# A change to a kernel

A Trainium2 kernel in Tile. Each change is traced through the code before it is run; then its result is given, and at the end why.

## The reference

~~~python
import math
import jax, jax.numpy as jnp
from jax import lax
import numpy as np
D_MODEL = 1024
BATCH = 1
SEQ = 256
DEPTH = 2
N_MIXERS = 2
N_HEADS = 16
HEAD_DIM = D_MODEL // N_HEADS
FOX_Q_BLOCK = 128
MOBA_BLOCK = 256
MOBA_TOP_K = 3
MOBA_Q_CHUNK = 32
REL_BUCKETS = 32
REL_MAX_DIST = 128
D_FF = ((8 * D_MODEL // 3 + 255) // 256) * 256
PLE_DIM = 256
RMS_EPS = 1e-6
N_FOX = (DEPTH + 1) // 2
N_MOBA = DEPTH // 2
kernel_name = "hybrid_fox_moba_t5bias_swiglu_ple"
def _rmsnorm(x, g):
    x32 = x.astype(jnp.float32)
    y = x32 * lax.rsqrt(jnp.mean(x32 * x32, axis=-1, keepdims=True) + RMS_EPS)
    return (y * g.astype(jnp.float32)).astype(x.dtype)
def _heads(t):
    b, s, _ = t.shape
    return t.reshape(b, s, N_HEADS, HEAD_DIM).transpose(0, 2, 1, 3)
def _merge_heads(o):
    b, h, s, d = o.shape
    return o.transpose(0, 2, 1, 3).reshape(b, s, h * d)
def _t5_bucket(rel):
    n = jnp.maximum(rel, 0)
    max_exact = REL_BUCKETS // 2
    nf = jnp.maximum(n, 1).astype(jnp.float32)
    large = max_exact + (jnp.log(nf / max_exact) / math.log(REL_MAX_DIST / max_exact)
                         * (REL_BUCKETS - max_exact)).astype(jnp.int32)
    large = jnp.minimum(large, REL_BUCKETS - 1)
    return jnp.where(n < max_exact, n, large)
def _fox_attention(q, k, v, log_f):
    b, h, s, d = q.shape
    nb = s // FOX_Q_BLOCK
    scale = HEAD_DIM ** -0.5
    c = jnp.cumsum(log_f, axis=-1)
    qb = q.reshape(b, h, nb, FOX_Q_BLOCK, d).transpose(2, 0, 1, 3, 4)
    cqb = c.reshape(b, h, nb, FOX_Q_BLOCK).transpose(2, 0, 1, 3)
    key_pos = jnp.arange(s)
    def block(args):
        qblk, cq, j = args
        t = j * FOX_Q_BLOCK + jnp.arange(FOX_Q_BLOCK)
        logits = jnp.einsum('bhqd,bhkd->bhqk', qblk, k).astype(jnp.float32) * scale
        logits = logits + cq[..., None] - c[:, :, None, :]
        logits = jnp.where(key_pos[None, :] <= t[:, None], logits, -jnp.inf)
        probs = jax.nn.softmax(logits, axis=-1).astype(v.dtype)
        return jnp.einsum('bhqk,bhkd->bhqd', probs, v)
    out = lax.map(block, (qb, cqb, jnp.arange(nb)))
    return out.transpose(1, 2, 0, 3, 4).reshape(b, h, s, d)
def _moba_attention(q, k, v, rel_table):
    b, h, s, d = q.shape
    scale = HEAD_DIM ** -0.5
    nblk = -(-s // MOBA_BLOCK)
    pad = nblk * MOBA_BLOCK - s
    kp = jnp.pad(k, ((0, 0), (0, 0), (0, pad), (0, 0)))
    vp = jnp.pad(v, ((0, 0), (0, 0), (0, pad), (0, 0)))
    kb = kp.reshape(b, h, nblk, MOBA_BLOCK, d)
    vb = vp.reshape(b, h, nblk, MOBA_BLOCK, d)
    kmean = jnp.mean(kb.astype(jnp.float32), axis=3).astype(q.dtype)
    n_sel = min(MOBA_TOP_K, nblk)
    n_chunks = s // MOBA_Q_CHUNK
    qc = q.reshape(b, h, n_chunks, MOBA_Q_CHUNK, d).transpose(2, 0, 1, 3, 4)
    table_ht = rel_table.T.astype(jnp.float32)
    bi = jnp.arange(b)[:, None, None, None]
    hi = jnp.arange(h)[None, :, None, None]
    hi5 = jnp.arange(h)[None, :, None, None, None]
    blk_ids = jnp.arange(nblk)
    in_blk = jnp.arange(MOBA_BLOCK)
    def chunk(args):
        qblk, ci = args
        t = ci * MOBA_Q_CHUNK + jnp.arange(MOBA_Q_CHUNK)
        own = (ci * MOBA_Q_CHUNK) // MOBA_BLOCK
        gate = jnp.einsum('bhqd,bhnd->bhqn', qblk, kmean).astype(jnp.float32)
        gate = jnp.where(blk_ids < own, gate, -jnp.inf)
        _, idx = lax.top_k(gate, n_sel)
        sel_valid = idx < own
        kg = kb[bi, hi, idx]
        vg = vb[bi, hi, idx]
        s_g = jnp.einsum('bhqd,bhqnkd->bhqnk', qblk, kg).astype(jnp.float32) * scale
        pos_g = idx[..., None] * MOBA_BLOCK + in_blk
        rel_g = t[None, None, :, None, None] - pos_g
        s_g = s_g + table_ht[hi5, _t5_bucket(rel_g)]
        s_g = jnp.where(sel_valid[..., None], s_g, -jnp.inf)
        ko = lax.dynamic_slice_in_dim(kp, own * MOBA_BLOCK, MOBA_BLOCK, axis=2)
        vo = lax.dynamic_slice_in_dim(vp, own * MOBA_BLOCK, MOBA_BLOCK, axis=2)
        s_o = jnp.einsum('bhqd,bhkd->bhqk', qblk, ko).astype(jnp.float32) * scale
        rel_o = t[:, None] - (own * MOBA_BLOCK + in_blk)[None, :]
        s_o = s_o + table_ht[:, _t5_bucket(rel_o)][None]
        s_o = jnp.where(rel_o >= 0, s_o, -jnp.inf)
        logits = jnp.concatenate(
            [s_g.reshape(b, h, MOBA_Q_CHUNK, n_sel * MOBA_BLOCK), s_o], axis=-1)
        probs = jax.nn.softmax(logits, axis=-1).astype(v.dtype)
        p_g = probs[..., :n_sel * MOBA_BLOCK].reshape(b, h, MOBA_Q_CHUNK, n_sel, MOBA_BLOCK)
        p_o = probs[..., n_sel * MOBA_BLOCK:]
        return (jnp.einsum('bhqnk,bhqnkd->bhqd', p_g, vg)
                + jnp.einsum('bhqk,bhkd->bhqd', p_o, vo))
    out = lax.map(chunk, (qc, jnp.arange(n_chunks)))
    return out.transpose(1, 2, 0, 3, 4).reshape(b, h, s, d)
def setup_inputs(seed: int = 0) -> dict:
    key = jax.random.key(seed)
    ks = jax.random.split(key, 20)
    f32 = jnp.float32
    D, H = D_MODEL, N_HEADS
    res_scale = (2.0 * DEPTH) ** -0.5
    def nrm(k, shape, scale):
        return jax.random.normal(k, shape, f32) * scale
    return {
        "x": nrm(ks[0], (BATCH, SEQ, D), 1.0),
        "p": nrm(ks[1], (DEPTH, BATCH, SEQ, PLE_DIM), 1.0),
        "attn_norm_g": 1.0 + nrm(ks[2], (DEPTH, D), 0.02),
        "fox_w_in": nrm(ks[3], (N_FOX, D, 3 * D + H), D ** -0.5),
        "fox_b_f": 2.0 + nrm(ks[4], (N_FOX, H), 0.5),
        "fox_w_o": nrm(ks[5], (N_FOX, D, D), D ** -0.5 * res_scale),
        "moba_w_in": nrm(ks[6], (N_MOBA, D, 3 * D), D ** -0.5),
        "moba_w_o": nrm(ks[7], (N_MOBA, D, D), D ** -0.5 * res_scale),
        "rel_bias_table": nrm(ks[8], (REL_BUCKETS, H), 0.5),
        "ffn_norm_g": 1.0 + nrm(ks[9], (DEPTH, D), 0.02),
        "ffn_w_in": nrm(ks[10], (DEPTH, D, 2 * D_FF), D ** -0.5),
        "ffn_w_out": nrm(ks[11], (DEPTH, D_FF, D), D_FF ** -0.5 * res_scale),
        "ple_norm_g": 1.0 + nrm(ks[12], (DEPTH, D), 0.02),
        "ple_w_gate": nrm(ks[13], (DEPTH, D, D), D ** -0.5),
        "ple_w_up": nrm(ks[14], (DEPTH, PLE_DIM, D), PLE_DIM ** -0.5 * res_scale),
        "final_norm_g": 1.0 + nrm(ks[15], (D,), 0.02),
    }
def reference(x, p, attn_norm_g, fox_w_in, fox_b_f, fox_w_o, moba_w_in, moba_w_o, rel_bias_table,
              ffn_norm_g, ffn_w_in, ffn_w_out, ple_norm_g, ple_w_gate, ple_w_up, final_norm_g):
    D = D_MODEL
    h = x
    for i in range(DEPTH):
        u = _rmsnorm(h, attn_norm_g[i])
        j = i // N_MIXERS
        if i % N_MIXERS == 0:
            proj = u @ fox_w_in[j]
            q, k, v = _heads(proj[..., :D]), _heads(proj[..., D:2 * D]), _heads(proj[..., 2 * D:3 * D])
            f_logit = proj[..., 3 * D:].astype(jnp.float32) + fox_b_f[j].astype(jnp.float32)
            log_f = jax.nn.log_sigmoid(f_logit).transpose(0, 2, 1)
            o = _fox_attention(q, k, v, log_f)
            h = h + _merge_heads(o) @ fox_w_o[j]
        else:
            proj = u @ moba_w_in[j]
            q, k, v = _heads(proj[..., :D]), _heads(proj[..., D:2 * D]), _heads(proj[..., 2 * D:])
            o = _moba_attention(q, k, v, rel_bias_table)
            h = h + _merge_heads(o) @ moba_w_o[j]
        u = _rmsnorm(h, ffn_norm_g[i])
        gu = u @ ffn_w_in[i]
        h = h + (jax.nn.silu(gu[..., :D_FF]) * gu[..., D_FF:]) @ ffn_w_out[i]
        gate = jax.nn.sigmoid(_rmsnorm(h, ple_norm_g[i]) @ ple_w_gate[i])
        h = h + gate * (p[i] @ ple_w_up[i])
    return _rmsnorm(h, final_norm_g)
_drawn_inputs = setup_inputs
def setup_inputs(seed=0):
    import zlib
    import numpy as np
    out = dict(_drawn_inputs(seed))
    spreads = {}
    factors = {'attn_norm_g': 7.763, 'ffn_norm_g': 5.152, 'ple_norm_g': 8.0, 'final_norm_g': 2.865}
    for name, (base, spread) in spreads.items():
        noise = np.random.default_rng([zlib.crc32(name.encode()), seed]).standard_normal(out[name].shape)
        drawn = base * np.exp(spread * noise) if base else spread * noise
        out[name] = __import__('jax').numpy.asarray(drawn.astype(out[name].dtype))
    for name, factor in factors.items():
        out[name] = (out[name] * factor).astype(out[name].dtype)
    return out
~~~

## The kernel

This version passes the check below. Parts that the changes do not touch are left out, as marked.

~~~python
import math
from contextlib import ExitStack, contextmanager, nullcontext
import numpy as np
import concourse.bass as bass
import concourse.tile as tile
from concourse import mybir
from concourse._compat import with_exitstack
F32 = mybir.dt.float32
F32R = mybir.dt.float32r
BF16 = mybir.dt.bfloat16
AF = mybir.ActivationFunctionType
ALU = mybir.AluOpType
P = 128
S = 256
D = 1024
KT = D // P
H = 16
DH = 64
NP = H // 2
DFF = 2816
FT = DFF // P
DP = 256
EPS = 1e-6
BUCKETS = 32
MAX_DIST = 128
BIG = 1e30
HW = 1024
HC = 512
NCHUNK = 54
WARM = 8
RAW = 7
RVW = 384
LINE = 64
APART = 16
FURTHER = 8
ENTRY = (0, 1)
PARTS = ((None, 0), (None, 1), (None, 2), (None, 3), (0, 4), (1, 4), (0, 6), (1, 6))
BEHIND = (3, 5, 7)
LOOSE = (0, 4)
DIRECT = 5
GAP = LINE - FURTHER
WW = HW + GAP
AHEAD = 48
GX = 64 + S
CON = 9 * LINE
REL = 4 * P + H + 1
ADD = REL + H
LOW = ADD + H
THIRD = LOW + 1
@with_exitstack
def trunk(ctx: ExitStack, tc: tile.TileContext, xg, wx, xr, pt, w, cst, gf, hot, out):
    nc = tc.nc
    one = ctx.enter_context(tc.tile_pool(name="one", bufs=1))
    work = ctx.enter_context(tc.tile_pool(name="work", bufs=2))
    tiny = ctx.enter_context(tc.tile_pool(name="tiny", bufs=2))
    ps = ctx.enter_context(tc.tile_pool(name="ps", bufs=8, space=bass.MemoryType.PSUM))
    dram = ctx.enter_context(tc.tile_pool(name="dram", bufs=1, space=bass.MemoryType.DRAM))
    def bank(name):
        return ps.tile([P, 512], F32, tag="bank", name=name)
    def f32(ap):
        return ap.bitcast(F32)
    mm = nc.tensor.matmul
    def mm3(o, a, b, start, stop, behind=()):
        (ah, al), (bh, bl) = a, b
        mm(o, ah, bh, start=start, stop=False, skip_group_check=True)
        mm(o, ah, bl, start=False, stop=False, skip_group_check=True)
        with ExitStack() as stack:
            for got in behind:
                stack.enter_context(tc.issue_after(got.ins))
            return mm(o, al, bh, start=False, stop=stop, skip_group_check=True)
    first_line = one.tile([P, 32], F32, name="first_line")
# ... lines 72 to 75 left out
    nc.gpsimd.memset(eps, EPS)
    def table(func, after=None):
        nc.scalar.activation(warm, ones if after is None else after, func)
    still = nc.const_aps.tensor(0.0, [P, 1], F32).bitcast(F32R)
# ... lines 80 to 83 left out
    h = one.tile([P, KT, S], F32, name="h")
    gx = one.tile([P, GX], F32, name="gx")
    nc.scalar.dma_start(gx[:, 0:GX - P], xg[:, 0:GX - P])
    gn = gx[:, 0:7 * KT].rearrange("p (n k) -> p n k", k=KT)
    hw = work.tile([P, 3, S + HW], F32, tag="bias", bufs=1, name="hw")
# ... lines 89 to 91 left out
    def half(at=0, entry=0, late=False):
        i = state["next"]
        state["next"] += 1
        if i not in (1, 2):
            raw = work.tile([P, HW + LINE], F32, tag="raw", bufs=RAW, name=f"raw{i}")
        ht, lt = (work.tile([P, HW + 2 * LINE], F32R, tag=n, bufs=6, name=f"{n}{i}") for n in ("whi", "wlo"))
        hi, lo = ht[:, at:at + HW], lt[:, at:at + HW]
        if entry:
            nc.sync.dma_start(raw[:, 0:HW], w[i - 2][:, 0:HW])
            nc.scalar.activation(hi, raw[:, 0:HW], AF.Copy)
            ats = [(at + FURTHER, 0, entry), (at + LINE, entry, HW)]
            for a, c0, c1 in ats:
                nc.vector.tensor_tensor(lt[:, a + c0:a + c1], raw[:, c0:c1], f32(hi[:, c0:c1]), op=ALU.subtract)
            return hi, [lt[:, a + k * P:a + (k + 1) * P] for a, c0, c1 in ats for k in range(c0 // P, c1 // P)]
        if i in (1, 2):
            raw = hw[:, i - 1, S:]
        parts = 2 if i < 2 else 1
        cs = [slice(q * HW // parts, (q + 1) * HW // parts) for q in range(parts)]
        for c in cs:
            if i in (1, 2):
                at = slice(c.start + (S if c.start else 0), c.stop + S)
                nc.sync.dma_start(hw[:, i - 1, at], wx[i - 1][:, at])
            else:
                queue = nc.scalar if i == 0 and c.start else nc.sync
                state["row"] = queue.dma_start(raw[:, c], w[max(i - 2, 0)][:, c])
                if i + c.start == 0:
                    nc.sync.dma_start(gx[:, GX - P:], xg[:, GX - P:])
        if i == 0:
            with tc.issue_after(state["row"].ins):
                table(AF.Abs_reciprocal_sqrt)
        for c in cs:
            if i < 3 and c.start == 0:
                nc.vector.tensor_copy(hi[:, c], raw[:, c])
                with tc.issue_after(state["hi0"].ins) if i else nullcontext():
                    got, low = nm.block(i, hx[i], 1 if i else 2)
            elif i == 0:
                with tc.issue_after(got.ins):
                    state["hi0"] = nc.scalar.activation(hi[:, c], raw[:, c], AF.Copy)
            else:
                state["hi"] = state[f"hi{i}"] = nc.scalar.activation(hi[:, c], raw[:, c], AF.Copy)
            if late:
                nc.gpsimd.tensor_tensor(lo, raw[:, 0:HW], f32(hi), op=ALU.subtract)
                continue
            with tc.issue_after(low.ins) if i == 0 else nullcontext():
                state["low"] = nc.vector.tensor_tensor(lo[:, c], raw[:, c], f32(hi[:, c]), op=ALU.subtract)
        return hi, lo
    def blocks(entry=(), late=False):
        hi, lo = half(APART, len(entry) * P, late)
        return [[t[k] if isinstance(t, list) else t[:, k * P:(k + 1) * P] for k in range(KT)] for t in (hi, lo)]
    def gapped(first=0):
        i = state["next"]
        state["next"] += 1
        raw = work.tile([P, HW + LINE], F32, tag="raw", bufs=RAW, name=f"raw{i}")
        at = slice(APART + FURTHER, APART + FURTHER + WW)
        ht, lt = (work.tile([P, HW + 2 * LINE], F32R, tag=n, bufs=6, name=f"{n}{i}")[:, at] for n in ("whi", "wlo"))
        nc.sync.dma_start(raw[:, 0:WW], w[i - 2])
        nc.scalar.activation(ht, raw[:, 0:WW], AF.Copy)
        state["lo"] = nc.vector.tensor_tensor(lt, raw[:, 0:WW], f32(ht), op=ALU.subtract)
        cs = [bool(n) * GAP + n * P for n in (_entered(first).index(k) for k in range(KT))]
        return [[t[:, c:c + P] for c in cs] for t in (ht, lt)]
    class Norm:
        def __init__(self, n):
            self.n = n
            self.pairs = work.tile([P, KT, 2, S], F32R, tag="act", name=f"g{n}")
            self.hi, self.lo = self.pairs[:, :, 0], self.pairs[:, :, 1]
            self.sum = work.tile([P, 2, S], F32, tag="row", name=f"sum{n}")
            self.parts = [self.sum]
            self.made = []
        def block(self, m, src, parts=1):
            g = gn[:, self.n, m:m + 1]
            cs = [slice(q * S // parts, (q + 1) * S // parts) for q in range(parts)]
            for c in cs:
                got = nc.scalar.activation(self.hi[:, m, c], src[:, c], AF.Copy, scale=g)
            for c in cs:
                low = nc.vector.scalar_tensor_tensor(self.lo[:, m, c], src[:, c], g, f32(self.hi[:, m, c]),
                                                     op0=ALU.mult, op1=ALU.subtract)
            self.made.append((got, low))
            return got, low
        def square(self, b, *src):
            if b:
                self.parts.append(work.tile([P, 2, S], F32, tag="t2k", bufs=3, name=f"sq{self.n}_{b}"))
            sq = self.parts[b]
            src = src or (h[:, 2 * b:2 * b + 2],)
            for i, a in enumerate(src):
                nc.scalar.activation(sq[:, i] if len(src) > 1 else sq, a, AF.Square)
        def take(self, *bs):
            for b in bs:
                for m in (2 * b, 2 * b + 1):
                    self.block(m, h[:, m])
                self.square(b)
        def total(self):
# ... lines 183 to 191 left out
            self.two = work.tile([P, 2, S], F32R, tag="t2k", bufs=3, name=f"two{self.n}")
# ... lines 193 to 203 left out
        def root(self):
# ... lines 205 to 211 left out
            self.row = work.tile([P, 2, S], F32, tag="row", name=f"row{n}")
# ... lines 213 to 218 left out
        def column(self):
            self.col = tiny.tile([P, 2], F32, tag="col", name=f"col{self.n}")
            for t in range(2):
                at = slice(t * P, (t + 1) * P)
                nc.vector.tensor_tensor_reduce(self.sum[:, 1, at], self.row[:, 1, at], ident, 1.0, 0.0, ALU.mult, ALU.add,
                                               self.col[:, t:t + 1])
        def spread(self, scale):
            nc.scalar.activation(self.row[:, 0], self.row[:, 1], AF.Copy, scale=scale)
        def both(self):
            return self.row[:, 1:2].to_broadcast([P, 2, S])
        def column_root(self):
            n = self.n
            if self.parts:
                self.total()
            pr = bank(f"pr{n}")
            for t in range(2):
                mm(pr[:, t:t + 1], self.sum[:, 0, t * P:(t + 1) * P], ones, start=True, stop=True, skip_group_check=True)
            ms = tiny.tile([P, 2], F32, tag="ms", name=f"ms{n}")
            nc.vector.tensor_scalar(ms, pr[:, 0:2], 1.0 / D, EPS, op0=ALU.mult, op1=ALU.add)
            self.col = tiny.tile([P, 2], F32, tag="col", name=f"col{n}")
            return nc.gpsimd.tensor_tensor(self.col, ms, nhalf, op=ALU.pow)
        def k(self, m):
            return self.hi[:, m], self.lo[:, m]
# ... lines 242 to 246 left out
    con = one.tile([P, CON], F32, name="con")
# ... lines 248 to 251 left out
    sel = tiny.tile([P, H], F32R, bufs=1, name="sel").bitcast(BF16)[:, 0:H]
    nc.gpsimd.tensor_copy(sel, sel32)
    rl = con[0:2 * BUCKETS, REL:REL + H]
    rr = tiny.tile([2 * BUCKETS, P], F32R, bufs=1, name="rr")
    hm = work.tile([2 * BUCKETS, 2 * RVW], F32, tag="e", bufs=4, name="hm")
    ht, rm = hm[:, 0:RVW], hm[0:H, RVW:]
    hot2 = work.tile([2 * BUCKETS, RVW], F32R, tag="e", bufs=4, name="hot2")
    nhalf = tiny.tile([P, 2], F32, bufs=1, name="nhalf")
    nc.gpsimd.memset(nhalf, -0.5)
    zero = one.tile([P, S], F32, name="zero")
    nc.gpsimd.memset(zero, 0.0)
    v = one.tile([P, 2, D], F32, name="v")
    def split(hi, lo, src):
        got = nc.scalar.activation(hi, src, AF.Copy)
        return got, nc.vector.tensor_tensor(lo, src, f32(hi), op=ALU.subtract)
    def tokens(o, x, t, w, start, stop, behind=()):
        at = slice(t * P, (t + 1) * P)
        return mm3(o, (x[0][:, at], x[1][:, at]), w, start, stop, behind)
    def pair_unit(bks, c, wt, x, ts=(0, 1), mid=None):
        for kk in range(2):
            k = 2 * c + kk
            if kk and mid:
                mid()
            for t in ts:
                tokens(bks[t], x(k), t, [w[:, kk * HC:(kk + 1) * HC] for w in wt], k == 0, k == KT - 1)
    def cross(bks, wt, ks, x, start, stop, turn=False):
        hi, lo = wt
        n = len(hi) // len(ks)
        steps = [(i, m) for m in range(n) for i in range(len(ks))] if turn else \
                [(i, m) for i in range(len(ks)) for m in range(n)]
        for i, m in steps:
            k = ks[i]
            o = bks[m // 2][:, m % 2 * S:m % 2 * S + S]
            got = mm3(o, (hi[i * n + m], lo[i * n + m]), x(k), k == start and m % 2 == 0, k == stop)
        return got
    def residual(b, bk, src=None):
        o, bk = h[:, 2 * b:2 * b + 2], bk.rearrange("p (m s) -> p m s", s=S)
        if src is None or b > 1:
            nc.vector.tensor_tensor(o, o if src is None else hr[:, 2 * b - 3:2 * b - 1], bk, op=ALU.add)
            return
        for i in range(2):
            nc.vector.tensor_tensor(o[:, i], src[2 * b + i], bk[:, i], op=ALU.add)
    moba = []
    def small():
        nc.sync.dma_start(hm, hot)
        table_parts()
    def fox_bias(nm):
        wg = work.tile([P, KT, 2 * H], F32, tag="sg", name="wg")
        nc.vector.tensor_tensor(wg[:, :, 0:H], wf32, gn[:, 0, :].unsqueeze(2).to_broadcast([P, KT, H]), op=ALU.mult)
        nc.gpsimd.tensor_copy(wg[:, :, H:], wg[:, :, 0:H])
        add4 = work.tile([P, 2 * S], F32R, tag="fp", bufs=4, name="add4")[:, 0:P]
# ... lines 303 to 307 left out
        quarters = work.tile([P, S], F32, tag="sg", name="quarters")
        qs = work.tile([P, 2, S], F32R, tag="fp", bufs=4, name="qs")
# ... lines 310 to 313 left out
        def gather():
            pf.append(bank("fsum"))
            rest.last = mm(pf[0][:, :S], add4, qs[:, 1], start=True, stop=True)
        def rest():
            f = work.tile([P, S], F32, tag="sg", name="f")
            nc.vector.tensor_tensor(f, pf[0][:, :S], nm.row[:, 1], op=ALU.mult)
            nc.vector.tensor_scalar(f, f, bfs, None, op0=ALU.add)
            a = work.tile([P, S], F32, tag="sg", name="fabs")
            nc.scalar.activation(a, f, AF.Abs)
            nc.scalar.activation(a, a, AF.Exp, scale=-1.0)
            state["hi"] = nc.scalar.activation(a, a, AF.Ln, bias=1.0)
            return lambda: summed(f, a)
        def summed(f, a):
            with tc.issue_after(state["low"].ins):
                nc.vector.scalar_tensor_tensor(f, f, 0.0, a, op0=ALU.min, op1=ALU.subtract)
            cum = one.tile([P, S], F32, name="cum")
            nc.vector.tensor_tensor_scan(cum, f, zero, 0.0, ALU.add, ALU.add)
            c = one.tile([P, 3 * P], F32R, name="c").bitcast(BF16)
            c, b = c[:, 0:3 * P], c[:, 3 * P:5 * P]
            for i, o in enumerate((f, c[:, P:])):
                nc.scalar.activation(b, f if i else cum, AF.Copy)
                nc.vector.scalar_tensor_tensor(o, b, con[:, THIRD + i:THIRD + i + 1], f if i else cum, op0=ALU.mult, op1=ALU.add)
            nc.gpsimd.tensor_copy(c[:, 0:P], c[:, P:2 * P])
            def add(i, sp):
                d = slice(i % 2 * DH, i % 2 * DH + DH)
                return mm(sp[:, 0:3 * P], sel[d, i:i + 1].to_broadcast([DH, P]), c[d], start=True, stop=False,
                          skip_group_check=True)
            return (lambda i: (mask[:, P:], mask)), add
        rest.gather = gather
        return rest
    def table_parts():
        r8 = rl.unsqueeze(1).to_broadcast([2 * BUCKETS, P // H, H])
        rr8 = rr.rearrange("p (r h) -> p r h", h=H)
        nc.gpsimd.tensor_copy(rr8, r8)
        low = slice(BUCKETS, 2 * BUCKETS)
        nc.gpsimd.tensor_tensor(rr8[low], r8[low], f32(rr8[low]), op=ALU.subtract)
        nc.gpsimd.tensor_copy(hot2, ht)
    def moba_bias():
        pb = bank("pb")
        mm(pb[:, :RVW], rr, hot2, start=True, stop=True)
        rv = work.tile([H, RVW], F32, tag="e", bufs=4, name="rv")
        nc.vector.scalar_tensor_tensor(rv, pb[:H, :RVW], -1.0, rm, op0=ALU.mult, op1=ALU.add)
        d1 = dram.tile([H, RVW], F32, name="d1")
        nc.sync.dma_start(d1, rv)
        d2 = [dram.tile([P, 4, RVW], F32, name=f"d2_{g}") for g in range(4)]
        bias = []
        def spread(g):
            nc.sync.dma_start(d2[g], bass.AP(tensor=d1.tensor, offset=d1.offset + 4 * g * RVW,
                                             ap=[[0, P], [RVW, 4], [1, RVW]]))
        def load(g):
            if g == 0:
                bias.append(work.tile([P, H, 2 * P], F32, tag="bias", bufs=1, name="bias1"))
            nc.sync.dma_start(bias[0][:, 4 * g:4 * g + 4],
                              bass.AP(tensor=d2[g].tensor, offset=d2[g].offset + P - 1,
                                      ap=[[4 * RVW - 1, P], [RVW, 4], [1, 2 * P]]))
        def at(i):
            return bias[0][:, i, P:2 * P], bias[0][:, i]
        return spread, load, (at, None)
    def enter(bks, x, w, k):
        steps = [(hf, a, 0, t) for hf in range(2) for a in range(2) for t in range(2)]
        if k == 0:
            steps[1:3] = steps[2:0:-1]
        for hf, a, b, t in steps + [(hf, 0, 1, t) for hf in range(2) for t in range(2)]:
            got = mm(bks[2 * t + hf], x[a][:, t * P:(t + 1) * P], w[b][:, hf * HC:(hf + 1) * HC],
                     start=k + a + b == 0, stop=k + b == KT, skip_group_check=True)
        return got
    def attention(layer, nm, mid, early, nf):
        vb = [bank(f"v{layer}_{b}") for b in range(4)]
        rest, ahead = None, []
        def row(k, hf, w):
            for t in range(2):
                got = tokens(vb[2 * t + hf], nm.k(k), t, w, k == 0, k == KT - 1,
                             (nm.last, rest.last) if layer + hf == 0 and k == KT - 1 and t else ())
            return got
        def cut(wt, a):
            return [w[:, a * HC:(a + 1) * HC] for w in wt]
# ... lines 390 to 427 left out
        def keep(hf):
            for t in range(2):
                nc.scalar.activation(v[:, t, hf * HC:(hf + 1) * HC], vb[2 * t + hf], AF.Copy, scale=nm.col[:, t:t + 1])
        def second(c, wt):
            for kk in range(2):
                got = row(2 * c + kk, 1, cut(wt, kk))
            return got
# ... lines 435 to 437 left out
        o = work.tile([P, NP, 2, S], F32R, tag="act", name=f"o{layer}")
# ... lines 439 to 443 left out
        def held(j):
            with ExitStack() as stack:
                for got in marks.get(j, ()):
                    stack.enter_context(tc.issue_after(got.ins))
                yield
        def weights(j, a):
            with held(j - 2), held("t" if j in BEHIND and a else None):
                if j in BEHIND and a == 0:
                    return gapped()
                return blocks(ENTRY if layer and j + a == 0 else ())
        def project(j, a):
# ... lines 455 to 470 left out
            t = work.tile([P, 2, S], F32, tag="qkt", bufs=3, name=f"qkt{layer}_{j}")
# ... lines 472 to 474 left out
            th = work.tile([P, 3 * P], F32R, tag="qkh", bufs=3, name=f"qkh{layer}_{j}")
            tl = work.tile([P, 3 * P], F32R, tag="qkl", bufs=3, name=f"qkl{layer}_{j}")
# ... lines 477 to 488 left out
        def scores(*js, then=()):
# ... lines 490 to 506 left out
            for n, j in enumerate(js):
                del qk[j]
                e = work.tile([P, 2, 3 * P], F32, tag="e", bufs=4, name=f"e{layer}_{j}")
                mn = tiny.tile([P, 2, 2, 2], F32, tag="mn", bufs=4, name=f"mn{layer}_{j}")
# ... lines 511 to 525 left out
        def inverse(j, mn):
            rc = tiny.tile([P, 2, 2], F32, tag="rc", bufs=4, name=f"rc{layer}_{j}")
            marks["rc"] = nc.vector.reciprocal(rc, mn[:, 1])
            return rc
        def scaled(j, e, mn, rc=None):
            rc = inverse(j, mn) if rc is None else rc
            for s in range(2):
                for q, c in enumerate((slice(0, P), slice(P, 3 * P))):
                    if j == NP - 2:
                        nc.vector.tensor_scalar(e[:, s, c], e[:, s, c], rc[:, s, q:q + 1], None, op0=ALU.mult)
                    else:
                        nc.scalar.activation(e[:, s, c], e[:, s, c], AF.Copy, scale=rc[:, s, q:q + 1])
            return rc
        def turn(j, e):
            near = j >= DIRECT
            t = work.tile([P, 4, 3, 2, 32], F32, tag="e", bufs=4, name=f"turn{layer}_{j}")
# ... lines 542 to 545 left out
            p = work.tile([P, 4, 3, 2, 32], F32, tag="pt", bufs=4, name=f"pt{layer}_{j}")
# ... lines 547 to 554 left out
            d = dram.tile([P, 6 * P], F32, name=f"dt{layer}_{j}")
            nc.gpsimd.dma_start(d, t.rearrange("p c b s x -> p (c b s x)"))
            def back():
                for i in range(4):
                    nc.gpsimd.dma_start(p[32 * i:32 * i + 32].rearrange("p c b s x -> p c (b s x)"),
                                        bass.AP(tensor=d.tensor, offset=d.offset + 192 * i,
                                                ap=[[6 * P, 32], [32 * 6 * P, 4], [1, 192]]))
            return back
        pts = {}
        def values(j, late=False):
            po = bank(f"po{layer}_{j}")
            heads = [(slice(s * DH, (s + 1) * DH), slice((2 * i + s) * DH, (2 * i + s + 1) * DH), pts.pop(2 * i + s),
                      po[:, (i - j) * S:(i - j + 1) * S]) for i in (j, j + 1) for s in range(2)]
            for n in (0, 2):
# ... lines 569 to 572 left out
            def out():
                src = po.rearrange("p (j s) -> p j s", s=S)
                marks["o"] = ()
                for c in (slice(0, 1), slice(1, 2)) if j == 4 else (slice(0, 2),):
                    at = slice(j + c.start, j + c.stop)
                    marks["o"] += split(oh[:, at], ol[:, at], src[:, c])
            if late:
# ... lines 580 to 600 left out
        def fetch(n, after):
            with held(after):
                ready[n] = blocks(ENTRY if n in LOOSE else (), n == 2)
        def wo(n, after):
            hf, k = PARTS[n]
            if n not in ready:
                fetch(n, after)
            for i in (hf or 0, 1 if hf is None else hf):
                if i not in wb:
                    wb[i] = [bank(f"wo{layer}_{i}_{b}") for b in range(2)]
            bks, ks = (wb[0] + wb[1], (k,)) if hf is None else (wb[hf], (k, k + 1))
            return cross(bks, ready.pop(n), ks, lambda k: (oh[:, k], ol[:, k]), 0, KT - 1, k == 6)
        def behind(ins, after, *parts):
            with tc.issue_after(ins.ins):
                for a in parts:
                    got = wo(a, after)
            return got
        def split_late(after):
            with held(after):
                return half()
# ... lines 621 to 658 left out
        for hf in range(2):
            if hf:
                wo(7, "third")
            for b in range(2):
                with tc.issue_after(low.ins) if hf + b == 0 else nullcontext():
                    residual(2 * hf + b, wb[hf][b], None if layer else hx)
                if hf + b == 0:
                    with held("third"):
# ... lines 667 to 670 left out
    def ffn(layer, nm, filler, np_):
        acc = []
        prod = {}
        def up(fs):
            bks = {f: bank(f"gu{layer}_{f}") for f in fs}
            def step(f, a, wt, k, start):
                mm3(bks[f][:, a * S:(a + 1) * S], (wt[0][k], wt[1][k]), nm.k(k), start, k == KT - 1)
# ... lines 678 to 688 left out
            for a in range(2):
                if fs[0] == 2:
                    with tc.issue_after(nm.made[KT - 1 if a else 1][0].ins), tc.issue_after(nm.summed.ins):
                        wt = blocks(ENTRY if a else ())
                else:
# ... lines 694 to 699 left out
        def gated(fs, bks):
            for f in fs:
                t = work.tile([P, 2, S], F32, tag="t2k", bufs=3, name=f"gut{layer}_{f}")
                nc.vector.tensor_tensor(t, bks[f].rearrange("p (a s) -> p a s", a=2), nm.both(), op=ALU.mult)
                sg = work.tile([P, S], F32, tag="sg", name=f"sg{layer}_{f}")
                nc.scalar.activation(sg, t[:, 0], AF.Silu)
                nc.vector.tensor_tensor(sg, sg, t[:, 1], op=ALU.mult)
                both = work.tile([P, 2, S], F32R, tag="fp", bufs=4, name=f"fp{layer}_{f}")
                split(both[:, 0], both[:, 1], sg)
                prod[f] = both[:, 0], both[:, 1]
        def down(f, wt):
            cross(acc[0] + acc[1], wt, (f,), lambda k: prod[k], 0, FT - 1)
        def last(f, hf):
            cross(acc[hf], blocks(ENTRY if layer and hf == 0 and f == FT - 2 else ()), (f, f + 1), lambda k: prod[k], 0, FT - 1, f == FT - 2)
# ... lines 714 to 729 left out
        for hf in range(2):
# ... lines 731 to 736 left out
    def ple_in(layer):
        p32 = work.tile([P, 2, S], F32, tag="t2k", bufs=3, name=f"p32_{layer}")
        nc.sync.dma_start(p32, pt[:, layer])
        phi = work.tile([P, 2, S], F32R, tag="e", bufs=4, name=f"phi{layer}")
        plo = work.tile([P, 2, S], F32R, tag="e", bufs=4, name=f"plo{layer}")
        split(phi, plo, p32)
        return phi, plo
    def ple_up(layer, pp):
# ... lines 745 to 747 left out
        if layer == 0:
            ut = work.tile([P, KT, S], F32, tag="bias", bufs=1, name="ut0")
# ... lines 750 to 756 left out
        ut = work.tile([P, 4, D], F32, tag="bias", bufs=1, name="ut1")
        for hf in range(2):
            cols = slice(hf * HC, (hf + 1) * HC)
            for t in range(2):
                bk = bks[2 * hf + t]
# ... lines 762 to 765 left out
    def ple(layer, nm, ut, nx):
        bks = [[bank(f"pg{layer}_{hf}_{t}") for t in range(2)] for hf in range(2)]
        def gates(hf):
            for b in range(2):
                sg = work.tile([P, 2, S], F32, tag="t2k", bufs=3, name=f"pgt0_{hf}_{b}")
                at = slice(4 * hf + 2 * b, 4 * hf + 2 * b + 2)
                nc.vector.tensor_tensor(sg, bks[hf][b].rearrange("p (m s) -> p m s", s=S), nm.both(), op=ALU.mult)
                nc.scalar.activation(sg, sg, AF.Sigmoid)
                nc.vector.tensor_tensor(sg, sg, ut[:, at], op=ALU.mult)
                nc.vector.tensor_tensor(h[:, at], h[:, at], sg, op=ALU.add)
                nx.take(2 * hf + b)
        if layer == 0:
# ... lines 778 to 785 left out
            return
        ht = ut[:, 2:4].rearrange("p f (a t x) -> p f a t x", a=4, t=2)
        end = work.tile([P, 3, D], F32, tag="act", name="end")
        gb, ys = end[:, 2], end[:, 0:2]
        nc.sync.dma_start(gb, bass.AP(tensor=gf.tensor, offset=gf.offset, ap=[[0, P], [1, D]]))
        def by_token(hf):
            o = end[:, hf].rearrange("p (c t m x) -> p c t m x", c=4, t=2, m=4)
            for t in range(2):
                nc.vector.transpose(o[:, :, t].rearrange("p c m x -> p m c x"),
                                    h[:, 4 * hf:4 * hf + 4, t * P:(t + 1) * P].rearrange("p m (y c) -> p m c y", c=4))
            for a in range(4):
                queue = nc.scalar if hf == 0 and a % 2 else nc.sync
                queue.dma_start(ht[:, hf, a].rearrange("p t x -> p (t x)"), end[32 * a:32 * a + 32, hf])
        def token(t, c0, c1):
            hf, a0, a1 = c0 // HC, c0 % HC // P, (c1 - 1) % HC // P + 1
            y = ys[:, t, hf * HC:hf * HC + HC].rearrange("p (m a x) -> p m a x", m=4, x=32)[:, :, a0:a1]
            return y, ht[:, hf, a0:a1, t].rearrange("p a (m x) -> p m a x", x=32)
        def gate(bk, t, c0, c1):
            at = slice(c0, c1)
            sg = work.tile([P, HC], F32, tag="t2k", bufs=3, name=f"pgt{layer}_{t}_{c0}")[:, 0:c1 - c0]
            first = nc.scalar.activation(sg, bk[:, c0 % HC:(c1 - 1) % HC + 1], AF.Sigmoid, scale=nm.col[:, t:t + 1])
            nc.vector.tensor_tensor(sg, sg, ut[:, t, at], op=ALU.mult)
            y, o = token(t, c0, c1)
            nc.vector.tensor_tensor(y, o, sg.rearrange("p (a m x) -> p m a x", m=4, x=32), op=ALU.add)
            return first
        def summed(t, c0, c1):
            y = token(t, c0, c1)[0]
            return y.rearrange("p m a x -> p m (a x)")
        for c in range(4):
            pair_unit(bks[0], c, half(), nm.k)
            if c == 1:
# ... lines 817 to 820 left out
            if c == 2:
                with tc.issue_after(nm.column_root().ins):
                    nc.gpsimd.drain()
                table(AF.Sigmoid, nm.col[:, 0:1])
        for t in range(2):
            gate(bks[0][t], t, 0, HC)
        ss = tiny.tile([P, 2, 3], F32, tag="ssf", bufs=1, name="ssf")
        ms = tiny.tile([P, 2, 3], F32, tag="msf", bufs=1, name="msf")
        col = tiny.tile([P, 2], F32, tag="col", name="colf")
        def square(t, i, c0, c1):
            sq = work.tile([P, HC], F32, tag="t2k", bufs=3, name=f"sqf{t}_{i}")
            return nc.scalar.activation(sq[:, 0:c1 - c0].rearrange("p (m x) -> p m x", m=4), summed(t, c0, c1), AF.Square, scale=D ** -0.5,
                                        accum_out=ss[:, t, i:i + 1])
        for t in range(2):
            square(t, 0, 0, HC)
            nc.vector.tensor_scalar(ms[:, t, 0:1], ss[:, t, 0:1], EPS, None, op0=ALU.add)
            nc.vector.tensor_tensor(ys[:, t, 0:HC], ys[:, t, 0:HC], gb[:, 0:HC], op=ALU.mult)
        wts = [half(AHEAD) for _ in range(4)]
        def part(i, bk):
            c0 = HC + i * S
            first = gate(bk, 1, c0, c0 + S)
            sq = work.tile([P, HC], F32, tag="t2k", bufs=3, name=f"sql{i}")
            hc = summed(1, c0, c0 + S)
            nc.vector.tensor_tensor_reduce(sq[:, 0:S].rearrange("p (m x) -> p m x", m=4), hc, hc, 1.0 / D, ms[:, 1, i:i + 1], op0=ALU.mult, op1=ALU.add,
                                           accum_out=ms[:, 1, i + 1:i + 2])
            if i == 1:
                nc.gpsimd.tensor_tensor(col[:, 1:2], ms[:, 1, 2:3], nhalf[:, 0:1], op=ALU.pow)
            return first
        def rows(t, c0, c1, queue):
            queue.dma_start(out[t * P:(t + 1) * P, c0:c1], ys[:, t, c0:c1])
        pair_unit(bks[1], 0, wts[0], nm.k, (0,))
        for c in range(1, 4):
            for i in range(2):
                for k in (2 * c, 2 * c + 1):
                    at = slice((k % 2) * HC + i * S, (k % 2) * HC + i * S + S)
                    tokens(bks[1][0][:, i * S:(i + 1) * S], nm.k(k), 0, [w[:, at] for w in wts[c]],
                           False, k == KT - 1)
        gate(bks[1][0], 0, HC, D)
        square(0, 1, HC, D)
        nc.vector.tensor_tensor(ys[:, 0, HC:], ys[:, 0, HC:], gb[:, HC:], op=ALU.mult)
        nc.gpsimd.tensor_tensor(col[:, 0:1], ss[:, 0, 1:2], ms[:, 0, 0:1], op=ALU.add)
        nc.gpsimd.tensor_tensor(col[:, 0:1], col[:, 0:1], nhalf[:, 0:1], op=ALU.pow)
        lb = (bks[1][1], bank("pgl"))
        for i in range(2):
            for k in range(KT):
                c0 = (k % 2) * HC + i * S
                tokens(lb[i][:, i * S:(i + 1) * S], nm.k(k), 1, [w[:, c0:c0 + S] for w in wts[k // 2]],
                       k == 0, k == KT - 1)
            last = part(i, lb[i])
        for c0 in (0, HC):
            c = slice(c0, c0 + HC)
            with tc.issue_after(last.ins):
                nc.scalar.activation(ys[:, 0, c], ys[:, 0, c], AF.Copy, scale=col[:, 0:1])
            rows(0, c0, c0 + HC, nc.sync)
        nc.scalar.activation(ys[:, 1, 0:HC], ys[:, 1, 0:HC], AF.Copy, scale=col[:, 1:2])
        rows(1, 0, HC, nc.scalar)
        for c in (slice(HC, HC + S), slice(HC + S, D)):
            nc.vector.scalar_tensor_tensor(ys[:, 1, c], ys[:, 1, c], col[:, 1:2], gb[:, c], op0=ALU.mult, op1=ALU.mult)
            rows(1, c.start, c.stop, nc.sync)
    for layer in range(2):
        nf = Norm(3 * layer + 1)
        if layer == 0:
# ... lines 883 to 886 left out
        np_ = Norm(3 * layer + 2)
        ffn(layer, nf, lambda pp=None: ple_in(layer) if pp is None else got.append(ple_up(layer, pp)), np_)
        nm = Norm(3) if layer == 0 else None
        ple(layer, np_, got[0], nm)
def _entered(first):
    return [first] + [k for k in range(KT) if k != first]
def _gapped(a, first=0):
    t = a.reshape(P, KT, P)[:, _entered(first)].reshape(P, HW)
    return np.concatenate([t[:, :P], np.zeros((P, GAP), t.dtype), t[:, P:]], axis=1)
def _turned(a):
    t = a.reshape(a.shape[:-1] + (2, 4, 4, 32))
    return np.swapaxes(t, -3, -2).reshape(a.shape)
def _rows(a):
    return list(a.reshape(-1, P, D))
def _cols(a, b):
    n = a.shape[1] // P
    t = np.stack([a, b]).reshape(2, KT, P, n, P)
    return list(t.transpose(3, 0, 2, 1, 4).reshape(2 * n, P, HW))
def _wide(a, c, hf):
    t = a.reshape(-1, P, D)[list(c), :, hf * HC:(hf + 1) * HC]
    return t.transpose(1, 0, 2).reshape(P, HW)
def _buckets():
    m = np.arange(RVW)
    n = np.maximum(S - 1 - m, 0)
    half = BUCKETS // 2
    nf = np.maximum(n, 1).astype(np.float32)
    large = half + (np.log(nf / np.float32(half)) / np.float32(math.log(MAX_DIST / half))
                    * np.float32(BUCKETS - half)).astype(np.int32)
    b = np.where(n < half, n, np.minimum(large, BUCKETS - 1))
    hot = np.zeros((BUCKETS, RVW), np.float32)
    hot[b[:S], m[:S]] = 1.0
    mask = np.zeros((H, RVW), np.float32)
    mask[:, S:] = BIG
    return hot, mask
def kernel(x, p, attn_norm_g, fox_w_in, fox_b_f, fox_w_o, moba_w_in, moba_w_o, rel_bias_table,
           ffn_norm_g, ffn_w_in, ffn_w_out, ple_norm_g, ple_w_gate, ple_w_up, final_norm_g):
    import concourse.bacc as bacc
    from concourse.bass_utils import run_bass_kernel_spmd
    ar = lambda a: np.asarray(a)
    x, p = ar(x), ar(p)
    fw, mw = ar(fox_w_in)[0], ar(moba_w_in)[0]
    fin, fout = ar(ffn_w_in), ar(ffn_w_out)
    seq = []
    for i in range(2):
        wi = fw if i == 0 else mw
        wo = ar(fox_w_o)[0] if i == 0 else ar(moba_w_o)[0]
        wv = wi[:, 2 * D:3 * D]
        seq += _rows(wv)[0:4] + [_wide(wv, (k, k + 1), 0) for k in (4, 6)]
        seq += [_gapped(a) if n in [2 * j for j in BEHIND] else a
                for n, a in enumerate(_cols(wi[:, :D], wi[:, D:2 * D]))]
        seq += [_wide(wv, (k, k + 1), 1) for k in (4, 6)]
        seq += [_rows(wo)[k] if hf is None else _wide(wo, (k, k + 1), hf) for hf, k in PARTS]
        a = _cols(fin[i][:, :DFF], fin[i][:, DFF:])
        a[0:2] = [_gapped(a[n], 6 + n) for n in range(2)]
        for f in range(4, FT, 2):
            a[2 * f] = _gapped(a[2 * f])
        o = _rows(fout[i])
        seq += a[0:4]
        for f in range(2, FT, 2):
            seq += a[2 * f:2 * f + 4]
            if f < FT - 2:
                seq += o[f - 2:f]
        seq.append(_wide(fout[i], (FT - 4, FT - 3), 0))
        seq += _rows(_turned(ar(ple_w_up)[i]) if i else ar(ple_w_up)[i])
        seq += [_wide(fout[i], (f, f + 1), hf) for f, hf in ((FT - 2, 0), (FT - 4, 1), (FT - 2, 1))]
        a = [_wide(_turned(ar(ple_w_gate)[i]) if i else ar(ple_w_gate)[i], (2 * c, 2 * c + 1), hf) for hf in range(2) for c in range(4)]
        seq += a if i else [_gapped(t) for t in a]
    xt = x[0].T.reshape(KT, P, S)
    wx = np.stack([np.concatenate([xt[k], seq[k]], axis=1) for k in (1, 2)])
    w = np.stack([np.pad(a, ((0, 0), (0, WW - a.shape[1]))) for a in seq[:1] + seq[3:]])
    assert w.shape == (4 * NCHUNK - 2, P, WW)
    g = [ar(attn_norm_g)[0], ar(ffn_norm_g)[0], ar(ple_norm_g)[0],
         ar(attn_norm_g)[1], ar(ffn_norm_g)[1], ar(ple_norm_g)[1], ar(final_norm_g)]
    gains = np.stack(g).reshape(7, KT, P).transpose(2, 0, 1)
    tri = np.where(np.arange(P)[None, :] > np.arange(P)[:, None], np.float32(BIG), np.float32(0))
    hot, rvm = _buckets()
    cst = np.concatenate([np.zeros((P, P), np.float32), tri, np.eye(P, dtype=np.float32),
                          fw[:, 3 * D:].reshape(KT, P, H).transpose(1, 0, 2).reshape(P, P),
                          np.tile(np.concatenate([np.eye(H)] * 3 + [np.zeros((H, H))]).astype(np.float32), (2, 1)), np.tile(ar(fox_b_f)[0][:, None], (8, 1))],
                         axis=1)
    cst = np.pad(cst, ((0, 0), (0, CON - cst.shape[1])))
    cst[:, ADD:ADD + H] = np.tile(np.eye(H, dtype=np.float32), (8, 1))
    cst[:, LOW] = np.where(np.arange(P) % 32 < H, np.float32(0), np.float32(-1))
    third = np.arange(P) % 64 // H
    cst[:, THIRD] = np.where(third > 0, np.float32(-1), np.float32(0))
    cst[:, THIRD + 1] = np.where(third == 2, np.float32(-1), np.float32(0))
    cst[:2 * BUCKETS, REL:REL + H] = np.tile(ar(rel_bias_table), (2, 1))
    ins = {
        "xg": np.concatenate([np.pad(gains.reshape(P, 7 * KT), ((0, 0), (0, GX - S - 7 * KT))), xt[0]], axis=1),
        "wx": wx,
        "xr": xt[3:].transpose(1, 0, 2).reshape(P, S + HW),
        "pt": p[:, 0].transpose(0, 2, 1).reshape(2, DP // P, P, S).transpose(2, 0, 1, 3),
        "w": w,
        "cst": cst,
        "gf": ar(final_norm_g)[None, :],
        "hot": np.concatenate([np.tile(hot, (2, 1)), np.pad(rvm, ((0, 2 * BUCKETS - H), (0, 0)))], axis=1),
    }
    ins = {k: np.ascontiguousarray(v) for k, v in ins.items()}
    nc = bacc.Bacc("TRN2", target_bir_lowering=False, num_devices=1, dynamic_dma_scratch_size=8192)
    args = [nc.dram_tensor(k, v.shape, mybir.dt.from_np(v.dtype), kind="ExternalInput").ap()
            for k, v in ins.items()]
    out = nc.dram_tensor("out", (S, D), F32, kind="ExternalOutput").ap()
    with tile.TileContext(nc) as tc:
        trunk(tc, *args, out)
    r = run_bass_kernel_spmd(nc, [ins], core_ids=[0])
    return r.results[0]["out"].reshape(1, S, D)
~~~

## The check

Each version is built for the chip and then run in the instruction-level simulator with its race detector on. The run must end, and the outputs must be finite and agree with the reference within bounds. A version can fail by a data race, a semaphore race, a deadlock, NaN or inf, wrong values, a read of memory that it has not written, or a refusal by the build. The simulator fills memory that was never written with NaN and refuses most reads of bytes that still belong to an earlier tile. Tile gives a tile its slot at its first write; tiles of one tag take their slots in the order in which the code first writes them, while other ready work may be reordered; a deadlock over slots is found when the kernel is built.

## Change 1, to the kernel above

~~~diff
--- before.py
+++ after.py
@@ -797,20 +797,19 @@
                 queue = nc.scalar if hf == 0 and a % 2 else nc.sync
                 queue.dma_start(ht[:, hf, a].rearrange("p t x -> p (t x)"), end[32 * a:32 * a + 32, hf])
         def token(t, c0, c1):
-            hf, a0, a1 = c0 // HC, c0 % HC // P, (c1 - 1) % HC // P + 1
-            y = ys[:, t, hf * HC:hf * HC + HC].rearrange("p (m a x) -> p m a x", m=4, x=32)[:, :, a0:a1]
-            return y, ht[:, hf, a0:a1, t].rearrange("p a (m x) -> p m a x", x=32)
+            hf, m0, m1 = c0 // HC, c0 % HC // P, (c1 - 1) % HC // P + 1
+            y = ys[:, t, c0:c1].rearrange("p (m a x) -> p m a x", a=4, x=32)
+            return y, ht[:, hf, :, t].rearrange("p a (m x) -> p m a x", x=32)[:, m0:m1]
         def gate(bk, t, c0, c1):
             at = slice(c0, c1)
             sg = work.tile([P, HC], F32, tag="t2k", bufs=3, name=f"pgt{layer}_{t}_{c0}")[:, 0:c1 - c0]
             first = nc.scalar.activation(sg, bk[:, c0 % HC:(c1 - 1) % HC + 1], AF.Sigmoid, scale=nm.col[:, t:t + 1])
             nc.vector.tensor_tensor(sg, sg, ut[:, t, at], op=ALU.mult)
             y, o = token(t, c0, c1)
-            nc.vector.tensor_tensor(y, o, sg.rearrange("p (a m x) -> p m a x", m=4, x=32), op=ALU.add)
+            nc.vector.tensor_tensor(y, o, sg.rearrange("p (m a x) -> p m a x", a=4, x=32), op=ALU.add)
             return first
         def summed(t, c0, c1):
-            y = token(t, c0, c1)[0]
-            return y.rearrange("p m a x -> p m (a x)")
+            return ys[:, t, c0:c1]
         for c in range(4):
             pair_unit(bks[0], c, half(), nm.k)
             if c == 1:
@@ -829,7 +828,7 @@
         col = tiny.tile([P, 2], F32, tag="col", name="colf")
         def square(t, i, c0, c1):
             sq = work.tile([P, HC], F32, tag="t2k", bufs=3, name=f"sqf{t}_{i}")
-            return nc.scalar.activation(sq[:, 0:c1 - c0].rearrange("p (m x) -> p m x", m=4), summed(t, c0, c1), AF.Square, scale=D ** -0.5,
+            return nc.scalar.activation(sq[:, 0:c1 - c0], summed(t, c0, c1), AF.Square, scale=D ** -0.5,
                                         accum_out=ss[:, t, i:i + 1])
         for t in range(2):
             square(t, 0, 0, HC)
@@ -841,7 +840,7 @@
             first = gate(bk, 1, c0, c0 + S)
             sq = work.tile([P, HC], F32, tag="t2k", bufs=3, name=f"sql{i}")
             hc = summed(1, c0, c0 + S)
-            nc.vector.tensor_tensor_reduce(sq[:, 0:S].rearrange("p (m x) -> p m x", m=4), hc, hc, 1.0 / D, ms[:, 1, i:i + 1], op0=ALU.mult, op1=ALU.add,
+            nc.vector.tensor_tensor_reduce(sq[:, 0:S], hc, hc, 1.0 / D, ms[:, 1, i:i + 1], op0=ALU.mult, op1=ALU.add,
                                            accum_out=ms[:, 1, i + 1:i + 2])
             if i == 1:
                 nc.gpsimd.tensor_tensor(col[:, 1:2], ms[:, 1, 2:3], nhalf[:, 0:1], op=ALU.pow)
@@ -856,10 +855,6 @@
                     tokens(bks[1][0][:, i * S:(i + 1) * S], nm.k(k), 0, [w[:, at] for w in wts[c]],
                            False, k == KT - 1)
         gate(bks[1][0], 0, HC, D)
-        square(0, 1, HC, D)
-        nc.vector.tensor_tensor(ys[:, 0, HC:], ys[:, 0, HC:], gb[:, HC:], op=ALU.mult)
-        nc.gpsimd.tensor_tensor(col[:, 0:1], ss[:, 0, 1:2], ms[:, 0, 0:1], op=ALU.add)
-        nc.gpsimd.tensor_tensor(col[:, 0:1], col[:, 0:1], nhalf[:, 0:1], op=ALU.pow)
         lb = (bks[1][1], bank("pgl"))
         for i in range(2):
             for k in range(KT):
@@ -867,6 +862,13 @@
                 tokens(lb[i][:, i * S:(i + 1) * S], nm.k(k), 1, [w[:, c0:c0 + S] for w in wts[k // 2]],
                        k == 0, k == KT - 1)
             last = part(i, lb[i])
+            if i == 0:
+                square(0, 1, HC, D)
+                nc.vector.tensor_tensor(ys[:, 0, HC:], ys[:, 0, HC:], gb[:, HC:], op=ALU.mult)
+                nc.gpsimd.tensor_tensor(col[:, 0:1], ss[:, 0, 1:2], ms[:, 0, 0:1], op=ALU.add)
+                nc.gpsimd.tensor_tensor(col[:, 0:1], col[:, 0:1], nhalf[:, 0:1], op=ALU.pow)
+                c = slice(HC, HC + S)
+                nc.vector.tensor_tensor(ys[:, 1, c], ys[:, 1, c], gb[:, c], op=ALU.mult)
         for c0 in (0, HC):
             c = slice(c0, c0 + HC)
             with tc.issue_after(last.ins):
@@ -874,9 +876,12 @@
             rows(0, c0, c0 + HC, nc.sync)
         nc.scalar.activation(ys[:, 1, 0:HC], ys[:, 1, 0:HC], AF.Copy, scale=col[:, 1:2])
         rows(1, 0, HC, nc.scalar)
-        for c in (slice(HC, HC + S), slice(HC + S, D)):
-            nc.vector.scalar_tensor_tensor(ys[:, 1, c], ys[:, 1, c], col[:, 1:2], gb[:, c], op0=ALU.mult, op1=ALU.mult)
-            rows(1, c.start, c.stop, nc.sync)
+        c = slice(HC, HC + S)
+        nc.vector.tensor_scalar(ys[:, 1, c], ys[:, 1, c], col[:, 1:2], None, op0=ALU.mult)
+        rows(1, HC, HC + S, nc.sync)
+        c = slice(HC + S, D)
+        nc.vector.scalar_tensor_tensor(ys[:, 1, c], ys[:, 1, c], col[:, 1:2], gb[:, c], op0=ALU.mult, op1=ALU.mult)
+        rows(1, HC + S, D, nc.sync)
     for layer in range(2):
         nf = Norm(3 * layer + 1)
         if layer == 0:
@@ -893,9 +898,6 @@
 def _gapped(a, first=0):
     t = a.reshape(P, KT, P)[:, _entered(first)].reshape(P, HW)
     return np.concatenate([t[:, :P], np.zeros((P, GAP), t.dtype), t[:, P:]], axis=1)
-def _turned(a):
-    t = a.reshape(a.shape[:-1] + (2, 4, 4, 32))
-    return np.swapaxes(t, -3, -2).reshape(a.shape)
 def _rows(a):
     return list(a.reshape(-1, P, D))
 def _cols(a, b):
@@ -947,9 +949,9 @@
             if f < FT - 2:
                 seq += o[f - 2:f]
         seq.append(_wide(fout[i], (FT - 4, FT - 3), 0))
-        seq += _rows(_turned(ar(ple_w_up)[i]) if i else ar(ple_w_up)[i])
+        seq += _rows(ar(ple_w_up)[i])
         seq += [_wide(fout[i], (f, f + 1), hf) for f, hf in ((FT - 2, 0), (FT - 4, 1), (FT - 2, 1))]
-        a = [_wide(_turned(ar(ple_w_gate)[i]) if i else ar(ple_w_gate)[i], (2 * c, 2 * c + 1), hf) for hf in range(2) for c in range(4)]
+        a = [_wide(ar(ple_w_gate)[i], (2 * c, 2 * c + 1), hf) for hf in range(2) for c in range(4)]
         seq += a if i else [_gapped(t) for t in a]
     xt = x[0].T.reshape(KT, P, S)
     wx = np.stack([np.concatenate([xt[k], seq[k]], axis=1) for k in (1, 2)])
~~~

### Trace

1. Hunks in order.
 - `token` selects the row chunk m (`m0:m1`) instead of the 32-block a. `y` becomes `ys[:, t, c0:c1]`.
 - `gate` views `sg` as (m a x). `summed` returns a flat slice.
 - `square` and the `tensor_tensor_reduce` in `part` write a flat `sq` (tag "t2k", bufs=3).
 - The tail of token half 0 (square, gain, two Pool operations on `col[:, 0:1]`) moves behind `part(0)`, with a new gain multiply on `ys[:, 1, 512:768]`.
 - The last loop is unrolled: a `tensor_scalar` for 512:768, the old `scalar_tensor_tensor` for 768:1024.
 - On the host, `_turned` goes away from `ple_w_up` and `ple_w_gate` of layer 1.

2. What does `ht` hold? In `by_token`, `h[:, 4*hf:4*hf+4, t*P:(t+1)*P]` is viewed with token = 4y+c. 32x32 block transposes put features 32a..32a+31 on x and y on the partition. So `end[32a+y, hf]` at (c, t, m, x) holds feature hf*512+128m+32a+x of token 128t+4y+c. The DMA sends rows 32a..32a+31, 1024 elements each, to 128 rows of 256: row 4y+c, then (t, m, x). Hence `ht[p, hf, a, t, m*32+x]` is feature hf*512+128m+32a+x of token 128t+p. These lines are unchanged.

3. Does the new `token` pick the right features? `ht[:, hf, :, t]` is [128, 4, 128]; `"p a (m x) -> p m a x"` with x=32 gives [128, 4, 4, 32] with m outermost.
 - (0, 512): m0=0, m1=511//128+1=4.
 - (512, 1024): remainders 0 and 511, so 0:4.
 - (512, 768): remainders 0 and 255, so 0:2.
 - (768, 1024): remainders 256 and 511, so 2:4.
 In each case `y` is `c1-c0` elements with a=4, x=32, m=4 or 2, the same shape as `o`. Element (m, a, x) of `y` lies at c0+128m+32a+x, the feature that `o` holds. For 768, `y`'s m=0 is chunk 2 and `o` starts at m0=2, so they agree.

4. Is `sg` in the same order? It is sigmoid of the gate bank times `ut[:, t, at]`. The removed host function stored position (hf, a, m, x) from original column (hf, m, a, x). Removing it gives natural columns from `_wide(ar(ple_w_gate)[i], ...)`, and the new view `"p (m a x) -> p m a x"` is natural. `ut` comes from `_rows(ar(ple_w_up)[i])`, natural too; its copies are partly left out (762 to 765) and not changed, while the only printed reordering was on the host, on both matrices. Both shed it together. Only two calls of `_turned` are printed and both are gone, so no name dangles.

5. Bank columns: for `lb[i]` the matmuls use weight columns `(k % 2) * HC + i * S` of the half-1 weights, hence natural features 512+256i onwards. They land at columns i*256, and `gate` reads `bk[:, c0 % HC:(c1 - 1) % HC + 1]`, i.e. 0:256 and 256:512. Flags and banks stay as they were.

6. Are the operands legal? The add in `gate` has three free dims, at most [4, 4, 32], fp32 in SBUF, as before. `o` steps 32, 256, 1 elements inside one partition's row. The flat square and reduce have matching [128, 512] or [128, 256] shapes. `tensor_scalar(..., col[:, 1:2], None, op0=ALU.mult)` has the form already used in `scaled`. The new multiply has two SBUF inputs, both starting at partition 0, so the Trainium skill's VectorE page's hazard over inputs in different quadrants is absent.

7. Is the sum of squares taken before the gain?
 - Half 0: `gate(bks[1][0], 0, HC, D)` writes `ys[:, 0, 512:]`, `square(0, 1, HC, D)` reads it, then `gb` multiplies. The code order is kept by the tracked read-then-write dependency between ScalarE and VectorE.
 - Half 1: in trip i=0, `part(0)` reads `hc` = columns 512:768 in the reduce, then the new multiply overwrites them. Trip i=1 touches only 768:1024, with its running value from `ms[:, 1, 1:2]`. No raw sum reads a gained column.

8. Is the gain applied exactly once? Columns 0:512 of both halves: multiplied in the `for t` loop, then Copy with `col`. Half 0, 512:1024: in the moved line, then Copy. Half 1, 512:768: new multiply, then `tensor_scalar` by `col[:, 1:2]` only. Half 1, 768:1024: `scalar_tensor_tensor` with both. Each column gets one `gb` and one root.

9. Who writes `col` before its reads? `col[:, 0:1]` gets `ss[:, 0, 1:2] + ms[:, 0, 0:1]` and the power in trip 0, after the square that fills `ss[:, 0, 1:2]`. `col[:, 1:2]` follows in trip 1 from `ms[:, 1, 2:3]`. The Copies come after both in the code. The Trainium skill's GPSIMD page warns that consecutive Pool instructions are no barrier between cores where one reads another core's partitions; the add and power are per partition, and Tile supplies semaphores for the dependency anyway.

10. Can the new "t2k" order jam? First writes run: A `pgt` of half 0, B `pgt` of part 0, C `sql0`, D `sqf0_1`, E `pgt` of part 1, F `sql1`. D takes A's slot, free once `gate(bks[1][0], ...)` has added; D itself needs only that gate's `ys`. E needs B, whose last reader is the add in `part(0)`. F needs C, dead after its reduce, and `sqf0_1` has no reader. No tile waits on a later one.

11. Could `issue_after(last.ins)` close a loop? `last` is the Sigmoid of `part(1)`, which needs matmuls, a slot and `nm.col`. The Copies of half 0 stand behind it, and neither the Sigmoid nor the moved square depends on them. The edge points one way.

12. Does writing `ys` clobber transposing scratch? `ys` is `end[:, 0:2]`, the scratch `by_token` used. A gate's add also reads `ht`, filled by the DMAs that read that scratch. Half 0's gates write `end[:, 0]` while `by_token(1)` uses `end[:, 1]`; in all cases the overlapping tile ranges are tracked by Tile. The `by_token` call sites are not printed (817 to 820) and are unchanged.

13. Weighing: layout, sums and gains agree by hand in all four column ranges, and slots and queues have no cycle. The riskiest new access is the early gain on `ys[:, 1, 512:768]`; it closes because `part(0)` emits the reduce over `hc` before it and `tensor_scalar` no longer applies `gb`. The forecast is that the version passes, with the unseen lines of `ple_up` as the residual doubt.

Verdict before the run: it passes the check (chance of passing: 94 in 100).

### Result

The version passed the check. It also gave the right result on a Trainium2 chip.

## Why change 1 passed

A near version gave wrong values:

~~~text
output 0 (1, 256, 1024): relative error 1.614e-01 (under 2e-2 is asked for); farthest at (0, 237, 621): 4.050816059112549 for 11.736462593078613
~~~

From that version to this one (the hunks that bear on the fault; 3 others are left out):

~~~diff
--- before.py
+++ after.py
@@ -798,7 +798,7 @@
                 queue.dma_start(ht[:, hf, a].rearrange("p t x -> p (t x)"), end[32 * a:32 * a + 32, hf])
         def token(t, c0, c1):
-            hf, a0, a1 = c0 // HC, c0 % HC // P, (c1 - 1) % HC // P + 1
-            y = ys[:, t, hf * HC:hf * HC + HC].rearrange("p (m a x) -> p m a x", m=4, x=32)[:, :, a0:a1]
-            return y, ht[:, hf, a0:a1, t].rearrange("p a (m x) -> p m a x", x=32)
+            hf, m0, m1 = c0 // HC, c0 % HC // P, (c1 - 1) % HC // P + 1
+            y = ys[:, t, c0:c1].rearrange("p (m a x) -> p m a x", a=4, x=32)
+            return y, ht[:, hf, :, t].rearrange("p a (m x) -> p m a x", x=32)[:, m0:m1]
         def gate(bk, t, c0, c1):
             at = slice(c0, c1)
@@ -807,9 +807,8 @@
             nc.vector.tensor_tensor(sg, sg, ut[:, t, at], op=ALU.mult)
             y, o = token(t, c0, c1)
-            nc.vector.tensor_tensor(y, o, sg.rearrange("p (a m x) -> p m a x", m=4, x=32), op=ALU.add)
+            nc.vector.tensor_tensor(y, o, sg.rearrange("p (m a x) -> p m a x", a=4, x=32), op=ALU.add)
             return first
         def summed(t, c0, c1):
-            y = token(t, c0, c1)[0]
-            return y.rearrange("p m a x -> p m (a x)")
+            return ys[:, t, c0:c1]
         for c in range(4):
             pair_unit(bks[0], c, half(), nm.k)
@@ -954,7 +950,7 @@
                 seq += o[f - 2:f]
         seq.append(_wide(fout[i], (FT - 4, FT - 3), 0))
-        seq += _rows(_turned(ar(ple_w_up)[i]) if i else ar(ple_w_up)[i])
+        seq += _rows(ar(ple_w_up)[i])
         seq += [_wide(fout[i], (f, f + 1), hf) for f, hf in ((FT - 2, 0), (FT - 4, 1), (FT - 2, 1))]
-        a = [_wide(_turned(ar(ple_w_gate)[i]) if i else ar(ple_w_gate)[i], (2 * c, 2 * c + 1), hf) for hf in range(2) for c in range(4)]
+        a = [_wide(ar(ple_w_gate)[i], (2 * c, 2 * c + 1), hf) for hf in range(2) for c in range(4)]
         seq += a if i else [_gapped(t) for t in a]
     xt = x[0].T.reshape(KT, P, S)
~~~

The place that could break is the early gain, `nc.vector.tensor_tensor(ys[:, 1, c], ys[:, 1, c], gb[:, c], op=ALU.mult)` with c = 512:768, run between `part(0)` and `part(1)`. It is right only if `part(0)` has written all of those 256 columns and `part(1)` writes none. The new `y = ys[:, t, c0:c1]...` ensures this: the parts own 512:768 and 768:1024.

The near version lacked that. Its `[:, :, a0:a1]` gave `part(0)` the 32-blocks a = 0, 1 in each of the four chunks m, and `part(1)` the blocks a = 2, 3. `part(1)` therefore wrote 576:640 and 704:768 after the gain, and the later `tensor_scalar` applies only `col[:, 1:2]`. Those 128 columns of tokens 128 to 255 lost `gb`.

The message fits. Token 237 is in half 1; column 621 is 512 + 109, so m = 0, a = 3. The ratio 11.736 / 4.051 is about 2.90, near the final-norm gain factor 2.865. One sixteenth of the outputs, each off by about 65 percent, gives roughly 0.16 if the relative error is a ratio of root mean squares (the root of one sixteenth is a quarter, times 0.65), against 1.614e-01. The natural weight order and the `(m a x)` view of `sg` must change along with `token`. The rule, one gain per column, comes from the code.

The trace in hindsight. The forecast was right. Steps 3, 7 and 8 decided it: `part(0)` writes exactly 512:768, "Trip i=1 touches only 768:1024", and each column gets one `gb`. The near run shows what a different column split does to that same early multiply.

Step 4 rested partly on left-out copies of `ut`, and step 12 on left-out call sites of `by_token`; the simulator pass and the correct chip result settle both doubts for this version.

The trace named the early gain as riskiest but closed it by its order after the reduce and by the missing `gb` in `tensor_scalar`. The protection the near run isolates is the contiguous ownership from step 3.

To carry over. When an in-place scale is moved between two partial writers of one buffer, list the exact columns that each writer's access pattern covers, and check that the scaled range is fully written before and not rewritten after.
